# A change to a kernel

A Trainium2 kernel in raw Bass. Each change is traced through the code before it is run; then its result is given, and at the end why.

## The inputs

From the reference program:

~~~python
D_MODEL = 1024
BATCH = 1
SEQ = 1024
DEPTH = 2
DEC_BATCH = 8
DEC_SEQ = 8
PAST_LEN = 1024
PAGE_SIZE = 128
N_A_LAYERS = DEPTH // 2
N_B_LAYERS = DEPTH - N_A_LAYERS
N_HEADS = 16
HEAD_DIM = D_MODEL // N_HEADS
CONV_WIDTH = 3
D_FF = -(-8 * D_MODEL // (3 * 256)) * 256
PLE_DIM = 256
Q_BLOCK = 128
EPS = 1e-6
FORGET_BIAS_INIT = 3.0
kernel_name = "yoco_shortconv_forgetting_attn_step"
_drawn_inputs = setup_inputs
def setup_inputs(seed: int = 0) -> dict:
    key = jax.random.key(seed)
    ks = jax.random.split(key, 28)
    n_pages = PAST_LEN // PAGE_SIZE
    n_used = DEC_BATCH * n_pages
    n_pool = n_used + n_used // 4
    def nrm(k, shape, scale):
        return jax.random.normal(k, shape, jnp.float32) * scale
    return {
        'x_prompt': nrm(ks[0], (BATCH, SEQ, D_MODEL), 1.0),
        'x_sample': nrm(ks[1], (DEC_BATCH, DEC_SEQ, D_MODEL), 1.0),
        'state_conv': nrm(ks[2], (N_A_LAYERS, DEC_BATCH, CONV_WIDTH - 1, D_MODEL), 1.0),
        'cache_k': nrm(ks[3], (n_pool, PAGE_SIZE, N_HEADS, HEAD_DIM), 1.0),
        'cache_v': nrm(ks[4], (n_pool, PAGE_SIZE, N_HEADS, HEAD_DIM), 1.0),
        'cache_logf': jax.nn.log_sigmoid(FORGET_BIAS_INIT + nrm(ks[5], (n_pool, PAGE_SIZE, N_HEADS), 1.0)),
        'page_table': jax.random.permutation(ks[6], n_pool)[:n_used].reshape(DEC_BATCH, n_pages).astype(jnp.int32),
        'p_prompt': nrm(ks[7], (DEPTH, BATCH, SEQ, PLE_DIM), 1.0),
        'p_sample': nrm(ks[8], (DEPTH, DEC_BATCH, DEC_SEQ, PLE_DIM), 1.0),
        'norm_g': 1.0 + nrm(ks[9], (DEPTH, 4, D_MODEL), 0.02),
        'w_in': nrm(ks[10], (N_A_LAYERS, D_MODEL, 3 * D_MODEL), D_MODEL ** -0.5),
        'w_conv': nrm(ks[11], (N_A_LAYERS, CONV_WIDTH, D_MODEL), CONV_WIDTH ** -0.5),
        'w_out': nrm(ks[12], (N_A_LAYERS, D_MODEL, D_MODEL), D_MODEL ** -0.5),
        'g_kv': 1.0 + nrm(ks[13], (D_MODEL,), 0.02),
        'w_k': nrm(ks[14], (D_MODEL, D_MODEL), D_MODEL ** -0.5),
        'w_v': nrm(ks[15], (D_MODEL, D_MODEL), D_MODEL ** -0.5),
        'w_f': nrm(ks[16], (D_MODEL, N_HEADS), D_MODEL ** -0.5),
        'b_f': FORGET_BIAS_INIT + nrm(ks[17], (N_HEADS,), 0.1),
        'w_q': nrm(ks[18], (N_B_LAYERS, D_MODEL, D_MODEL), D_MODEL ** -0.5),
        'w_o': nrm(ks[19], (N_B_LAYERS, D_MODEL, D_MODEL), D_MODEL ** -0.5),
        'w_gate': nrm(ks[20], (DEPTH, D_MODEL, D_FF), D_MODEL ** -0.5),
        'w_up': nrm(ks[21], (DEPTH, D_MODEL, D_FF), D_MODEL ** -0.5),
        'w_down': nrm(ks[22], (DEPTH, D_FF, D_MODEL), D_FF ** -0.5),
        'w_ple': nrm(ks[23], (DEPTH, PLE_DIM, D_MODEL), PLE_DIM ** -0.5),
        'w_ple_gate': nrm(ks[24], (DEPTH, D_MODEL, D_MODEL), D_MODEL ** -0.5),
    }
def setup_inputs(seed=0):
    import zlib
    import numpy as np
    out = dict(_drawn_inputs(seed))
    spreads = {}
    factors = {'g_kv': 2.74}
    for name, (base, spread) in spreads.items():
        noise = np.random.default_rng([zlib.crc32(name.encode()), seed]).standard_normal(out[name].shape)
        drawn = base * np.exp(spread * noise) if base else spread * noise
        out[name] = __import__('jax').numpy.asarray(drawn.astype(out[name].dtype))
    for name, factor in factors.items():
        out[name] = (out[name] * factor).astype(out[name].dtype)
    return out
~~~

## The kernel

This version passes the check below. Parts that the changes do not touch are left out, as marked.

~~~python
from contextlib import ExitStack
import concourse.bass as bass
from concourse import mybir
F32 = mybir.dt.float32
F32R = mybir.dt.float32r
I32 = mybir.dt.int32
ALU = mybir.AluOpType
ACT = mybir.ActivationFunctionType
AX_X = mybir.AxisListType.X
ds = bass.ds
P = 128
D = 1024
C = D // P
SEQ = 1024
NB, NQ = 8, 8
NS = NB * NQ
T = SEQ + NS
H, DH = 16, 64
# ... lines 19 to 25 left out
NT = len(TILES)
TOKB = [(128 * i, 128) for i in range(8)] + [(SEQ, NS)]
NTB = len(TOKB)
# ... lines 29 to 31 left out
SLAB0, BLK0 = {}, {}
_s = _b = 0
for _name, _ns, _nb in STAGES:
    SLAB0[_name], BLK0[_name] = _s, _b
    _s, _b = _s + _ns, _b + _nb
SLABS, BLKS = _s, _b
RAWS = 2
HLS = 2
# ... lines 40 to 48 left out
ROW_G, ROW_KV, ROW_CONV, ROW_STATE, NVEC = 0, 8, 9, 12, 28
REG = C * T * 4
B0 = 16640
A_H, A_XH, A_XL, A_Y, A_G = (B0 + i * REG for i in range(5))
A_RAW = B0 + 5 * REG
A_WH = A_RAW + RAWS * 4096
A_WL = A_WH + HLS * 4096
A_STG = A_WL + HLS * 4096
A_MISC = A_STG + 8192
def trunk(nc, ins, outs):
# ... lines 59 to 63 left out
    kT_dram = nc.dram_tensor("kT_scratch", [D, T], F32).ap()
    fsum_dram = nc.dram_tensor("fsum_scratch", [2, H, SEQ], F32R).ap()
    def sb(name, shape, dt, off):
        return nc.alloc_sbuf_tensor_at(name, shape, dt, offset=off)
# ... lines 68 to 72 left out
    vT = sb("vT", [P, C, T], F32, A_Y)
    qo = sb("qo", [P, C, T], F32, A_G)
# ... lines 75 to 114 left out
    ident = misc("ident", [P, P])
# ... lines 116 to 124 left out
    lf = misc("lf", [P, NTB, H])
    bf = misc("bf", [H, 1])
    ptab = misc("ptab", [1, NB * NPG], I32)
    segm = misc("segm", [H, NS])
    one16 = misc("one16", [H, 1])
    fsum_new = misc("fsum_new", [H, NS])
    conv_rows = sb("conv_rows", [2 + 2 * NB, D], F32, A_STG)
    fz = sb("fz", [H, T], F32, A_G + 6 * T * 4)
    flog = sb("flog", [H, T], F32, A_G + 7 * T * 4)
    k_raw = sb("k_raw", [P, SEQ], F32, A_RAW + 4096)
    q_raw = sb("q_raw", [P, SEQ], F32, A_WH + 4096)
    k_hh = [sb(f"k_hh{i}", [P, SEQ], F32R, A_XH + 16384 * i) for i in range(2)]
# ... lines 137 to 153 stand in the diff
    sprob = sb("sprob", [P, NK + NS], F32, A_Y)
    o_rows = sb("o_rows", [P, 2 * P], F32, A_WL + 4096)
    sstat = sb("sstat", [P, 8], F32, A_Y + 4704)
    kpage = [sb(f"kpage{i}", [P, D], F32, A_Y + 4736 + 4096 * i) for i in range(4)]
    k_newT = sb("k_newT", [P, C, NS], F32, A_Y + 21120)
    lf_page = sb("lf_page", [P, NPG, H], F32, A_Y + 23168)
    nexpand = sb("nexpand", [H, P], F32, A_Y + 23680)
    qsel = sb("qsel", [NQ, P], F32, A_Y + 24192)
# ... lines 162 to 171 left out
    with ExitStack() as ctx:
        psum = ctx.enter_context(nc.psum_tensor("psum", [P, 8, 512], F32))
        def sem(name):
            return ctx.enter_context(nc.semaphore(name))
        def acc(b, t):
            return psum[:, 3 * (b % 2) + t, 0:TILES[t][1]]
        raw_landed = [sem(f"raw_landed{i}") for i in range(RAWS)]
        hi_ready = sem("hi_ready")
        lo_ready = sem("lo_ready")
        slab_used = sem("slab_used")
        acc_ready = sem("acc_ready")
        acc_free = sem("acc_free")
        consts = sem("consts")
# ... lines 185 to 189 left out
        rows_stored = [sem(f"rows_stored{i}") for i in range(2)]
# ... lines 191 to 207 left out
        kT_stored = sem("kT_stored")
        wf_landed, wf_hi_s, wf_lo_s = sem("wf_landed"), sem("wf_hi_s"), sem("wf_lo_s")
        f_acc, f_z = sem("f_acc"), sem("f_z")
        f_act, f_step = sem("f_act"), sem("f_step")
        f_stored = sem("f_stored")
        f_tr = sem("f_tr")
# ... lines 214 to 226 stand in the diff
        vpage_landed = [sem(f"vpage_landed{i}") for i in range(NPG)]
        lfpage_landed = sem("lfpage_landed")
        qbd_zero, qbd_ready = sem("qbd_zero"), sem("qbd_ready")
# ... lines 230 to 236 left out
        passed = sem("passed")
        block = ctx.enter_context(nc.Block())
        TR_X, TR_K, TR_V, TR_Y = 0, NTB, 2 * NTB, 3 * NTB
        ROWS0 = {TR_K: 0, TR_V: NTB - 8, TR_Y: NTB + 1}
        QBS = (7, 6, 1, 0, 5, 4, 3, 2)
        NI = len(QBS)
        NITEMS, NPAIRS = NI * H, NI * H // 2
        NG, HEADG = [], 0
# ... lines 245 to 254 left out
        def s_view(i):
            nk = (QBS[i % NI] + 1) * P
            b = S_AT[i % NI]
            return psum[:, b, 0:nk] if nk <= 512 else psum[:, b:b + 2, :].rearrange("p a b -> p (a b)")[:, 0:nk]
        def groups(i):
            nb = QBS[i % NI] + 1
            g = HEADG * (i // NI) + NG[i % NI]
# ... lines 262 to 271 stand in the diff
            if isinstance(b, int) and b == 0:
                return 13, 7, 6
            return b * 21 + 10, b * 11 + 5, b * 10 + 5
# ... lines 275 to 279 left out
        def _(sp):
            def cols(w, c0, n=P, k=C):
                return w[:, ds(c0, n)].rearrange("(k p) n -> p k n", p=P)
            def load(n, slot, src, k, width):
                if isinstance(n, int) and n < RAWS:
                    pass
                else:
                    sp.wait_ge(lo_ready, n + 1)
                sp.dma_start(raw[slot][:, :].rearrange("p (k n) -> p k n", k=k), src)\
                    .then_inc(raw_landed[slot], 16)
            def plain(name, w, skip=0, take=C):
                for m in range(skip, take):
                    load(SLAB0[name] + m, m % 2, cols(w, m * P), C, P)
# ... lines 293 to 317 left out
            def ple(layer):
                rows = w_ple[layer].rearrange("(k p) n -> p k n", p=P)
                for u in range(2):
                    load(SLAB0[f"pp{layer}"] + u, u, rows[:, :, u * 512:(u + 1) * 512], 2, 512)
                plain(f"pg{layer}", w_ple_gate[layer])
            ffn("ffn0", 0)
            ple(0)
            plain("k", w_k)
            plain("q", w_q[0])
            plain("v", w_v)
# ... lines 328 to 333 stand in the diff
                for pg in range(NPG):
                    sp.wait_ge(kpage_used, b * NPG + (pg + 1))
                    page = sp.value_load(ptab[0:1, ds(b * NPG + pg, 1)], min_val=0, max_val=POOL - 1)
                    sp.dma_start(kpage[pg % 4][:, :], k_pages[ds(page, 1)].rearrange("o t d -> (o t) d"))\
                        .then_inc(kpage_landed[pg % 4], 16)
            sp.wait_ge(so_taken, 4 * NB)
            plain("o", w_o[0], 1)
# ... lines 341 to 343 left out
        def _(pool):
            def mask(t, pattern, base, cm, op=ALU.is_ge, fill=MASKED):
                pool.affine_select(out=t, in_=t, compare_op=op, fill=fill, base=base, pattern=pattern,
                                   channel_multiplier=cm).then_inc(consts, 1)
            for tb, (t0, n) in enumerate(TOKB):
                dst = x_nat[:, tb, :] if tb < 8 else xs_nat[:, :]
                src = x_prompt[0, t0:t0 + n, :] if tb < 8 else x_sample.rearrange("b t d -> (b t) d")
                if tb == 3:
                    for r0, n_, s in ((ROW_G, 8, norm_g.rearrange("l k d -> (l k) d")),
# ... lines 353 to 355 left out
                        pool.dma_start(vec_nat[r0:r0 + n_, :], s).then_inc(vec_landed, 16)
                pool.dma_start(dst, src).then_inc(x_landed[tb], 16)
                if tb == 0:
                    pool.memset(ident[:, :], 0.0).then_inc(consts, 1)
                    pool.memset(ones[:, :], 1.0).then_inc(consts, 1)
                    pool.memset(eps_c[:, :], EPS).then_inc(consts, 1)
                    pool.wait_ge(consts, 3)
# ... lines 363 to 369 left out
            def ffn(layer, y_free):
                pool.wait_ge(rb_used, y_free)
                pool.memset(y[:, :, :], 0.0).then_inc(y_zero, 1)
                pool.wait_ge(acc_ready, NT * (BLK0[f"pp{layer}"] - C))
# ... lines 374 to 378 left out
            def store_rows(tr0, prompt, sample):
                for tb, (t0, n) in enumerate(TOKB):
# ... lines 381 to 384 left out
                    pool.dma_start(dst, rows_out[r % 2][0:n, :]).then_inc(rows_stored[r % 2], 16)
            pool.wait_ge(acc_free, ACCS + NT * (BLK0["k"] + 8))
            pool.dma_start(kT_dram.rearrange("(c p) t -> p c t", p=P), y[:, :, :]).then_inc(kT_stored, 16)
            pool.wait_ge(f_step, 2)
            pool.dma_start(logf_prompt[0].rearrange("(b p) h -> p b h", p=P), lf[:, 0:8, :])\
                .then_inc(f_stored, 16)
            pool.dma_start(logf_sample.rearrange("b t h -> (b t) h"), lf[P - NS:P, 8, :]).then_inc(f_stored, 16)
            store_rows(TR_K, k_prompt[0].rearrange("t h d -> t (h d)"), k_sample.rearrange("b t h d -> (b t) (h d)"))
            pool.wait_ge(wf_lo_s, 1)
            pool.memset(causal[:, :], 0.0).then_inc(consts, 1)
            pool.wait_ge(consts, 5)
            mask(causal[:, :], [[-1, P]], 0, 1)
            pool.wait_ge(f_step, 7)
# ... lines 398 to 437 stand in the diff
                if tb < 8:
                    pool.dma_start(v_prompt[0, t0:t0 + n].rearrange("t h d -> t (h d)"), v_keys[:, tb, :])\
                        .then_inc(v_stored, 16)
                else:
                    pool.dma_start(v_sample.rearrange("b t h d -> (b t) (h d)"), rows_out[NTB % 2][0:n, :])\
                        .then_inc(rows_stored[NTB % 2], 16)
            v_pages = cache_v.rearrange("n t h d -> n t (h d)")
            def load_lf(b):
                for pg in range(NPG):
                    page = pool.value_load(ptab[0:1, ds(b * NPG + pg, 1)], min_val=0, max_val=POOL - 1)
                    pool.dma_start(lf_page[:, pg, :], cache_logf[ds(page, 1)].rearrange("o t h -> (o t) h"))\
                        .then_inc(lfpage_landed, 16)
            def load_v(b):
                for pg in range(NPG):
                    pool.wait_ge(spv_done, b * (NPG + 1) + (pg + 1))
# ... lines 453 to 458 stand in the diff
            pool.wait_ge(consts, 9)
            mask(nexpand[:, :], [[1, H], [0, NQ]], 0, -1, ALU.not_equal, -1.0)
            mask(qsel[:, :], [[0, H], [1, NQ]], 0, -1, ALU.not_equal, 1.0)
            mask(wmask[:, :], [[1, 120]], -56, 0)
            pool.wait_ge(consts, 12)
            mask(wmask[:, :], [[-1, 120]], 56, 1)
            for r in range(2):
                pool.wait_ge(rows_stored[r], 16 * 5)
            for i in range(2):
                pool.memset(qdiag[i][:, :, :], 0.0).then_inc(qbd_zero, 1)
            pool.dma_start(k_newT[:, :, :], kT_dram[:, SEQ:T].rearrange("(c p) t -> p c t", p=P))\
                .then_inc(new_landed, 16)
# ... lines 471 to 483 stand in the diff
            with pool.Fori(0, NB - 1) as b:
                pool.wait_ge(cum_ready, b + 1)
                pool.sem_inc(passed, 1)
# ... lines 487 to 491 left out
            pool.wait_ge(rows_stored[0], 16 * (NTB + 1))
            pool.wait_ge(rows_stored[1], 16 * NTB)
# ... lines 494 to 496 left out
        def _(act_e):
            A = nc.scalar.activation
            def hi(n2, slot, gain=None):
                act_e.wait_ge(raw_landed[slot], n2 * 16 + 16)
                act_e.wait_ge(slab_used, n2 * 2 + (slot + 1))
                if gain is None:
                    A(w_hi[slot][:, :], raw[slot][:, :], ACT.Copy).then_inc(hi_ready, 1)
# ... lines 504 to 508 left out
            def hi_run(n, count, gain=None):
                for j in range(n, n + count):
                    hi(j // 2, j % 2, gain)
# ... lines 512 to 627 left out
            def ple(layer):
# ... lines 629 to 640 left out
                for m in range(C):
# ... lines 642 to 644 left out
                    for t, (t0, n) in enumerate(TILES):
                        q = (layer * C + m) * NT + t
                        act_e.wait_ge(acc_ready, NT * (b0 + 2 * m + 1) + t + 1)
                        if q >= NT:
                            act_e.wait_ge(ple_added, q + 1 - NT)
                        A(act[:, t0:t0 + n], acc(b0 + 2 * m + 1, t), ACT.Sigmoid).then_inc(ple_sig, 1)
# ... lines 651 to 664 left out
            hi_run(SLAB0["q"], 1, ROW_G + 4)
            act_e.wait_ge(f_z, NT)
            A(flog[:, :], fz[:, :], ACT.Abs).then_inc(f_act, 1)
            act_e.wait_ge(f_act, 1)
            A(flog[:, :], flog[:, :], ACT.Exp, scale=-1.0).then_inc(f_act, 1)
            act_e.wait_ge(f_act, 2)
            A(flog[:, :], flog[:, :], ACT.Ln, bias=ones[0:H, :]).then_inc(f_act, 1)
            for m in range(C):
# ... lines 673 to 698 stand in the diff
                        act_e.wait_ge(pt_ready, g + 1)
                        if i >= 4:
# ... lines 701 to 719 stand in the diff
                act_e.wait_ge(st_ready, count)
                A(kT[pg // 4][:, 0:4, (pg % 4) * P:(pg % 4 + 1) * P],
                  psum[:, 4, :].rearrange("p (c t) -> p c t", c=4), ACT.Copy).then_inc(st_act, 1)
            def sample_exps(b, par):
                act_e.wait_ge(ss_max, b + 1)
                A(sprob[:, 0:NK], psum[:, 2 * par:2 * par + 2, :].rearrange("p a b -> p (a b)"), ACT.Exp,
                  bias=sstat[:, 2:3], accum_out=sstat[:, 3:4]).then_inc(ss_exp, 1)
                A(sprob[:, NK:NK + NS], psum[:, 6, 0:NS], ACT.Exp,
                  bias=sstat[:, 2:3], accum_out=sstat[:, 4:5]).then_inc(ss_exp, 1)
            def sample_probT(b, count):
                act_e.wait_ge(spv_done, b * (NPG + 1) + NPG + 1)
                act_e.wait_ge(st_ready, count + 1)
                A(sprobT[:, 0:4, :], psum[:, 4, :].rearrange("p (c t) -> p c t", c=4), ACT.Copy).then_inc(st_act, 1)
                act_e.wait_ge(st_ready, count + 3)
                A(sprobT[0:NS, 8, :], psum[0:NS, 4, 0:P], ACT.Copy).then_inc(st_act, 1)
            def out_back(b):
                act_e.wait_ge(so_tr, b + 1)
                cols = ds(b * NQ + SEQ, NQ)
                for i in range(2):
                    A(qo_pairs(0, DH, i, cols), po_pairs(0, DH, i), ACT.Copy).then_inc(so_taken, 1)
            def next_in(b, count):
# ... lines 741 to 743 left out
                A(lf_pageT[:, 0:512], psum[0:H, 4, :], ACT.Copy).then_inc(st_act, 1)
# ... lines 745 to 782 left out
        def _(dve):
# ... lines 784 to 786 left out
            def lo(n2, slot, gain=None):
# ... lines 788 to 791 left out
                else:
                    for c in range(C):
                        part = slice(c * P, (c + 1) * P)
# ... lines 795 to 873 left out
            with dve.Fori(0, C // 2) as i:
                for u in range(2):
                    m = i * 2 + u
                    mm = ds(m, 1)
# ... lines 878 to 882 left out
                    def after(k):
# ... lines 884 to 935 left out
            def plain(name, dst, gain_next, scale=None, gain=None, squares=None, after=None, two=False):
                n0, b0 = SLAB0[name], BLK0[name]
                for m in range(C):
                    if two and m == 0:
                        pass
                    elif m < C - 1:
                        lo_run(n0 + m + 1, 1, gain)
                    elif gain_next != "none":
                        lo_run(n0 + m + 1, 1, gain_next)
                    for t, (t0, n) in enumerate(TILES):
                        tile_ready(b0 if two and m < 2 else b0 + m, t, t == NT - 1, two and m < 2,
                                   1 if two and m == 1 else 0)
                        if scale is None:
                            V.tensor_copy(dst[:, m, t0:t0 + n], acc(b0 + m, t)).then_inc(acc_free, 1)
                        else:
                            V.tensor_scalar(dst[:, m, t0:t0 + n], acc(b0 + m, t), scale, None, ALU.mult)\
                                .then_inc(acc_free, 1)
                    if squares and m > 1:
                        add_squares(squares, m - 1)
                    if after:
                        after(m)
                if squares:
                    add_squares(squares, C - 1)
# ... lines 959 to 1060 left out
            for t, (t0, n) in enumerate(TILES):
                dve.wait_ge(f_acc, t + 1)
                V.tensor_scalar(fz[:, t0:t0 + n], psum[0:H, 6 + t % 2, 0:n], bf[:, 0:1], None, ALU.add).then_inc(f_z, 1)
            dve.wait_ge(f_act, 3)
            V.scalar_tensor_tensor(flog[:, :], fz[:, :], 0.0, flog[:, :], ALU.min, ALU.subtract)\
                .then_inc(f_step, 1)
            def key_row(m):
                if m == 0:
                    dve.wait_ge(f_tr, 1)
                    V.tensor_copy(lf[:, :, :], psum[:, 6, 0:NTB * H].rearrange("p (b n) -> p b n", b=NTB))\
                        .then_inc(f_step, 1)
                row(TR_K, m, 7)
            plain("q", qo, ROW_KV, scale=SCALE, gain=ROW_G + 4, after=key_row)
            row(TR_K, 8, 7)
            V.memset(segm[:, :], 1.0).then_inc(f_step, 1)
            V.memset(one16[:, :], 1.0).then_inc(f_step, 1)
# ... lines 1077 to 1097 stand in the diff
                V.reduce_max(nmx[:, i % 4:i % 4 + 1], s_view(i), AX_X, negate=True).then_inc(s_max, 1)
            def take_probT(i):
                for g, kb, nb in groups(i):
                    if g % 2:
                        dve.wait_ge(pt_ready, g + 1)
                        if i >= 4:
# ... lines 1104 to 1133 stand in the diff
                dve.wait_ge(st_ready, count)
                dve.sem_inc(kpage_used, 1)
                V.tensor_copy(kT[pg // 4][:, 4:8, (pg % 4) * P:(pg % 4 + 1) * P],
                              psum[:, 5, :].rearrange("p (c t) -> p c t", c=4)).then_inc(st_dve, 1)
            def queries(b, par):
                cols = ds(b * NQ + SEQ, NQ)
                qd = qdiag[par][:, :, :].rearrange("p (j i) n -> p j i n", i=2)
                for i in range(2):
                    copy(qd[0:DH, :, i, 16 * i:16 * i + NQ], qo_pairs(0, DH, i, cols)).then_inc(qbd_ready, 1)
                    copy(qd[DH:P, :, i, 16 * i + NQ:16 * i + 2 * NQ], qo_pairs(DH, P, i, cols)).then_inc(qbd_ready, 1)
            def sample_max(b, par):
# ... lines 1145 to 1147 left out
                V.reduce_max(sstat[:, 1:2], psum[:, 6, 0:NS], AX_X, negate=True).then_inc(sp_step, 1)
                dve.wait_ge(sp_step, b * 4 + 2)
                V.tensor_tensor(sstat[:, 2:3], sstat[:, 0:1], sstat[:, 1:2], ALU.min).then_inc(ss_max, 1)
            def row_sums(b):
                dve.wait_ge(ss_exp, b * 2 + 4)
                V.tensor_tensor(sstat[:, 5:6], sstat[:, 3:4], sstat[:, 4:5], ALU.add).then_inc(sp_step, 1)
                dve.wait_ge(sp_step, b * 4 + 3)
                V.reciprocal(sstat[:, 6:7], sstat[:, 5:6]).then_inc(sp_step, 1)
            def sample_out(b, count):
# ... lines 1157 to 1160 left out
                V.tensor_scalar(o_rows[:, :], psum[:, 7, 0:2 * P], sstat[:, 6:7], None, ALU.mult).then_inc(so_rows, 1)
            def out_back(b):
                dve.wait_ge(so_tr, b + 1)
                cols = ds(b * NQ + SEQ, NQ)
                for i in range(2):
                    copy(qo_pairs(DH, P, i, cols), po_pairs(DH, P, i)).then_inc(so_taken, 1)
# ... lines 1167 to 1227 left out
        def _(pe):
            M = nc.tensor.matmul
# ... lines 1230 to 1233 left out
            def slab(n, slot):
                pe.wait_ge(lo_ready, n + (RAWS + 1))
            def tile_in_parts(blocks, xh, xl, xs0, t):
# ... lines 1237 to 1244 left out
                for out, slot in blocks:
# ... lines 1246 to 1248 left out
                    ins.then_inc(acc_ready, 1)
# ... lines 1250 to 1255 left out
            def block8(blk, par, slot, xh, xl, xs0=None):
                for t, (t0, n) in enumerate(TILES):
# ... lines 1258 to 1263 left out
                        ins = three(acc(par, t), w_hi[slot][:, k], w_lo[slot][:, k],
                                    xh[:, c, t0:t0 + n], xl[:, c, t0:t0 + n], c == 0, c == C - 1)
                    ins.then_inc(acc_ready, 1)
# ... lines 1267 to 1274 stand in the diff
                    for half in range(2):
                        for c in range(4):
                            ins = src_of(tb, t0, n, half, c, 2 * (g % 3) + half)
                        ins.then_inc(tr_ready, 1)
            def norm(name, seq):
                all_ones = ones[:, 0:1].broadcast_to([P, P])
                for k, (kind, t) in enumerate(seq):
# ... lines 1282 to 1286 left out
                    if kind == "post" or name == "n_kv":
                        pe.wait_ge(psq_added, 7 * PQ[name] + 7)
                        M(out, all_ones, SSUM[name][:, t0:t0 + n], start=True, stop=True).then_inc(post_sum, 1)
                        continue
                    for j in range(4):
# ... lines 1292 to 1294 left out
                        M(out, all_ones, sqp[q % 2][:, 1, 0:n], start=False, stop=j == 3).then_inc(sq_used, 1)
            pe.sem_inc(sq_used, 2)
            pe.wait_ge(consts, 4)
# ... lines 1298 to 1317 left out
            def plain(name, xh, xl, xs0=None, after=None, two=False, start=0):
                if two:
                    first_two(SLAB0[name], BLK0[name], xh, xl, xs0)
                for m in range(2 if two else start, C):
                    slab(SLAB0[name] + m, m % 2)
                    block8(BLK0[name] + m, m, m % 2, xh, xl, xs0)
                    if after:
                        after(m)
# ... lines 1326 to 1425 left out
            def key_row(tb):
                g, (t0, n) = TR_K + tb, TOKB[tb]
                if tb == 0:
                    pe.wait_ge(f_step, 1)
# ... lines 1430 to 1432 left out
                    ins.then_inc(f_tr, 1)
                    pe.wait_ge(f_step, 2)
# ... lines 1435 to 1438 left out
                        ins = out_of(y)(tb, t0, n, half, c, 6 + half)
                    ins.then_inc(tr_ready, 1)
            pe.wait_ge(acc_free, ACCS + NT * (BLK0["k"] + 8))
# ... lines 1442 to 1447 stand in the diff
                pe.wait_ge(tr_dve, TR_V)
                for tb in range(8):
                    ins = nc.tensor.transpose(psum[0:H, 6 + tb // 4, (tb % 4) * P:(tb % 4 + 1) * P], lf[:, tb, :],
                                              ident[:, :])
                    if tb % 4 == 3:
# ... lines 1453 to 1463 stand in the diff
                if i % NI == 0:
                    pe.wait_ge(aug_landed[hh], 32 * (g // 2 + 1))
                    pe.wait_ge(low_split, 2 * g + 2)
                if i >= S_BACK[i % NI]:
                    pe.wait_ge(exp_done, i - S_BACK[i % NI] + 1)
                qs = slice(qb * P, (qb + 1) * P)
                for part in range((qb + 4) // 4):
# ... lines 1471 to 1474 left out
                    M(out, q_hl[hh][:, qs], k_hh[hh][:, k0:k1], start=True, stop=False)
                    M(out, q_high[hh][:, qs], k_low[hh][:, k0:k1], start=False, stop=not diag)
                    if diag:
                        M(psum[:, b + part, k1 - k0 - P:k1 - k0], ident_r[:, :], causal_r[:, :], start=False,
                          stop=True).then_inc(s_ready, 1)
            def transpose_probs(i):
                pe.wait_ge(exp_done, i + 1)
# ... lines 1482 to 1509 stand in the diff
                if i + 2 < NITEMS:
                    scores(i + 2)
# ... lines 1512 to 1523 stand in the diff
                pe.wait_ge(kpage_landed[pg % 4], b * 32 + 16 * (pg // 4 + 1))
                for half in range(2):
                    pe.wait_ge((st_act, st_dve)[half], (na, nv)[half] + 1)
                    for c in range(4):
                        f0 = (4 * half + c) * P
                        ins = nc.tensor.transpose(psum[:, 4 + half, c * P:(c + 1) * P], kpage[pg % 4][:, f0:f0 + P],
                                                  ident[:, :])
# ... lines 1531 to 1651 left out
    arrays, ins, outs = {}, [], []
# ... lines 1653 to 1661 left out
~~~

## The check

Each version is built for the chip and then run in the instruction-level simulator with its race detector on. The run must end, and the outputs must be finite and agree with the reference within bounds. A version can fail by a data race, a semaphore race, a deadlock, NaN or inf, wrong values, a read of memory that it has not written, or a refusal by the build. The simulator fills memory that was never written with NaN and refuses most reads of bytes that still belong to an earlier tile. The race detector takes semaphore waits and drains, with what follows from them, as order. Queue order serves between TensorE's matmuls and transposes, except in the row-tile case below; on another engine it does not order a compute instruction's write after an earlier compute instruction's read, whatever the distance. It also counts as data races, when nothing orders them, two engines on one PSUM bank and 32-partition quadrant, reads included; two matmuls from different row tiles of one tiling mode into one bank and quadrant; and two Pool instructions in which different Q7 cores both read or both write the same 16 partitions, the cores being counted from each operand's start partition. A wait on an engine's compute instruction covers its earlier compute instructions. Most reads of SBUF or PSUM bytes last written under another tensor's name are refused, padding included.

## Change 1, to the kernel above

~~~diff
--- before.py
+++ after.py
@@ -137,17 +137,17 @@
     k_low = [sb(f"k_low{i}", [DH + 4, SEQ], F32R, A_XH + 16384 * i + 4096) for i in range(2)]
     q_hl = [sb(f"q_hl{i}", [P, SEQ], F32R, A_XH + 16384 * i + 8192) for i in range(2)]
     q_high = [sb(f"q_high{i}", [DH + 4, SEQ], F32R, A_XH + 16384 * i + 12288) for i in range(2)]
-    fsum = sb("fsum", [H, SEQ], F32, A_XH + 16384)
-    fsum_hi = sb("fsum_hi", [H, SEQ], F32R, A_XH + 16384 + 8192)
-    fsum_lo = sb("fsum_lo", [H, SEQ], F32R, A_XH + 16384 + 4096)
+    fsum = sb("fsum", [H, SEQ], F32, A_STG)
+    fsum_hi = sb("fsum_hi", [H, SEQ], F32R, A_STG + 4096)
+    fsum_lo = sb("fsum_lo", [H, SEQ], F32R, A_STG)
     prob = [sb(f"prob{i}", [P, SEQ], F32, A_Y + 4736 + 4096 * i) for i in range(2)]
     probT = [sb(f"probT{i}", [P, 8, P], F32, off) for i, off in
              enumerate((A_Y, A_Y + 12928, A_Y + 17024, A_Y + 29792))]
     v_keys = sb("v_keys", [P, 8, D], F32, A_XL)
     nmx = sb("nmx", [P, 8], F32, A_Y + 4608)
-    rsum = sb("rsum", [P, 8], F32, A_Y + 4640)
-    rinv = sb("rinv", [P, 4, 1], F32, A_Y + 4672)
-    rinv_row = sb("rinv_row", [P, P], F32, A_Y + 4096)
+    rsum = sb("rsum", [P, 2 * 8], F32, A_Y + 4096)
+    rinv = sb("rinv", [P, 2 * 8, 1], F32, A_Y + 4160)
+    rinv_row = sb("rinv_row", [P, 512], F32, A_XL + 32768)
     NK = NPG * PAGE
     kT = [sb(f"kT{i}", [P, C, 512], F32, A_XH + 16384 * i) for i in range(2)]
     v_page = sb("v_page", [P, NPG, D], F32, A_XL)
@@ -214,13 +214,14 @@
         fs_stored = sem("fs_stored")
         v_stored = sem("v_stored")
         aug_one, mask_ready = sem("aug_one"), sem("mask_ready")
-        head_landed = sem("head_landed")
+        head_landed = [sem(f"head_landed{i}") for i in range(2)]
+        head_raw_landed = sem("head_raw_landed")
         aug_landed = [sem(f"aug_landed{i}") for i in range(2)]
         low_split = sem("low_split")
         s_ready, s_max, exp_done = sem("s_ready"), sem("s_max"), sem("exp_done")
         pt_ready, pt_act, pt_dve = sem("pt_ready"), sem("pt_act"), sem("pt_dve")
         pv_done, rinv_s, o_taken = sem("pv_done"), sem("rinv_s"), sem("o_taken")
-        rinv_row_ready = sem("rinv_row_ready")
+        rinv_spread, rinv_row_ready = sem("rinv_spread"), sem("rinv_row_ready")
         tab_landed = sem("tab_landed")
         new_landed = sem("new_landed")
         kpage_landed = [sem(f"kpage_landed{i}") for i in range(4)]
@@ -262,10 +263,8 @@
             return [(g, 0, nb)] if nb <= 4 else [(g, 0, 4), (g + 1, 4, nb - 4)]
         def groups_through(i):
             return groups(i)[-1][0] + 1
-        def o_view(u):
-            return psum[DH * u:DH * u + DH, 7, 0:P]
-        def rinv_view(u):
-            return psum[DH * u:DH * u + DH, 7, P:2 * P]
+        def o_view(u, qb):
+            return psum[DH * u:DH * u + DH, 7, P * (qb // 2):P * (qb // 2) + P]
         def ready(blk, t, two=False, second=0):
             return blk * NT + (2 * t + second + 1 if two else second * NT + t + 1)
         def st_before(b):
@@ -328,6 +327,14 @@
             plain("o", w_o[0], 0, 1)
             sp.dma_start(ptab[:, :], page_table.rearrange("(o b) n -> o (b n)", o=1)).then_inc(tab_landed, 16)
             sp.wait_ge(tab_landed, 16)
+            sp.wait_ge(acc_ready, NT * (BLK0["v"] + 8))
+            sp.wait_ge(kT_stored, 16)
+            for g in range(H):
+                hh, mm = g % 2, g // 2
+                if g:
+                    sp.wait_ge(low_split, 2 * g)
+                sp.dma_start(k_raw[0:DH, :], kT_dram[DH * g:DH * g + DH, 0:SEQ]).then_inc(head_raw_landed, 16)
+                sp.dma_start(q_raw[DH:P, :], qo[DH * hh:DH * hh + DH, mm, 0:SEQ]).then_inc(head_raw_landed, 16)
             sp.wait_ge(pv_done, NPAIRS)
             k_pages = cache_k.rearrange("n t h d -> n t (h d)")
             with sp.Fori(0, NB) as b:
@@ -398,40 +405,40 @@
             pool.dma_start(fsum_dram[0], fsum_hi[:, :]).then_inc(fs_stored, 16)
             pool.dma_start(fsum_dram[1], fsum_lo[:, :]).then_inc(fs_stored, 16)
             pool.wait_ge(kT_stored, 16)
-            pool.wait_ge(aug_one, 5)
-            def load_head(hp, hh):
-                keys = kT_dram[ds(hp * P + DH * hh, DH), 0:SEQ]
-                queries = qo[DH * hh:DH * hh + DH, ds(hp, 1), 0:SEQ].rearrange("p o t -> p (o t)")
-                pool.dma_start(k_raw[0:DH, :], keys).then_inc(head_landed, 16)
-                pool.dma_start(q_raw[DH:P, :], queries).then_inc(head_landed, 16)
+            pool.wait_ge(acc_ready, NT * (BLK0["v"] + 8))
+            def load_head(g):
+                hh, mm = g % 2, g // 2
+                keys = kT_dram[DH * g:DH * g + DH, 0:SEQ]
+                queries = qo[DH * hh:DH * hh + DH, mm, 0:SEQ]
+                if g > 1:
+                    pool.wait_ge(s_ready, NI * (g - 1))
                 for half in range(2):
                     part = slice(DH * half, DH * half + DH)
-                    pool.dma_start(k_hh[hh][part, :], keys).then_inc(head_landed, 16)
-                    pool.dma_start(q_hl[hh][part, :], queries).then_inc(head_landed, 16)
-                pool.dma_start(q_high[hh][0:DH, :], queries).then_inc(head_landed, 16)
-            def low_parts(hp, hh):
-                pool.wait_ge(head_landed, hp * 224 + 112 * (hh + 1))
-                pool.sem_inc(passed, 1)
+                    pool.dma_start(k_hh[hh][part, :], keys).then_inc(head_landed[hh], 16)
+                    pool.dma_start(q_hl[hh][part, :], queries).then_inc(head_landed[hh], 16)
+                pool.dma_start(q_high[hh][0:DH, :], queries).then_inc(head_landed[hh], 16)
+            def load_rows(g):
+                for t, r in ((k_low, DH), (q_high, DH + 2)):
+                    pool.dma_start(t[g % 2][r:r + 2, :], fsum_dram[:, g, :]).then_inc(aug_landed[g % 2], 16)
+            def low_parts(g):
+                hh = g % 2
+                pool.wait_ge(head_raw_landed, 32 * (g + 1))
+                pool.wait_ge(head_landed[hh], 80 * (g // 2 + 1))
                 nc.gpsimd.tensor_tensor(k_low[hh][0:DH, :], k_raw[0:DH, :], k_hh[hh][0:DH, :].bitcast(F32), ALU.subtract)\
                     .then_inc(low_split, 1)
-                pool.wait_ge(low_split, hp * 4 + (2 * hh + 1))
-                pool.sem_inc(passed, 1)
+                pool.wait_ge(low_split, 2 * g + 1)
                 nc.gpsimd.tensor_tensor(q_hl[hh][DH:P, :], q_raw[DH:P, :], q_hl[hh][DH:P, :].bitcast(F32), ALU.subtract)\
                     .then_inc(low_split, 1)
-            def load_rows(hp, hh):
-                for t, r in ((k_low, DH), (q_high, DH + 2)):
-                    pool.dma_start(t[hh][r:r + 2, :], fsum_dram[:, ds(hp * 2 + hh, 1), :]
-                                   .rearrange("a o t -> a (o t)")).then_inc(aug_landed[hh], 16)
-            load_head(0, 0)
+                pool.wait_ge(low_split, 2 * g + 2)
+            load_head(0)
+            load_head(1)
+            pool.wait_ge(consts, 6)
+            pool.wait_ge(aug_one, 5)
             pool.wait_ge(fs_stored, 32)
-            load_rows(0, 0)
-            load_rows(0, 1)
-            pool.wait_ge(consts, 6)
-            low_parts(0, 0)
-            pool.wait_ge(low_split, 2)
-            load_head(0, 1)
-            low_parts(0, 1)
-            pool.wait_ge(low_split, 4)
+            load_rows(0)
+            load_rows(1)
+            low_parts(0)
+            low_parts(1)
             for tb, (t0, n) in enumerate(TOKB):
                 pool.wait_ge(tr_act, TR_V + tb + 1)
                 pool.wait_ge(tr_dve, TR_V + tb + 1)
@@ -453,6 +460,9 @@
                     page = pool.value_load(ptab[0:1, ds(b * NPG + pg, 1)], min_val=0, max_val=POOL - 1)
                     pool.dma_start(v_page[:, pg, :], v_pages[ds(page, 1)].rearrange("o t d -> (o t) d"))\
                         .then_inc(vpage_landed[pg], 16)
+            load_head(2)
+            load_rows(2)
+            low_parts(2)
             pool.memset(nexpand[:, :], 0.0).then_inc(consts, 1)
             pool.memset(qsel[:, :], 0.0).then_inc(consts, 1)
             pool.memset(wmask[:, :], 0.0).then_inc(consts, 1)
@@ -471,13 +481,11 @@
             pool.dma_start(v_new[:, :], v_sample.rearrange("b t h d -> (b t) (h d)")).then_inc(new_landed, 16)
             pool.wait_ge(tab_landed, 16)
             load_lf(0)
-            with pool.Fori(1, H // 2) as hp:
-                for hh in range(2):
-                    pool.wait_ge(low_split, hp * 4 + 2 * hh)
-                    pool.wait_ge(s_ready, hp * 16 + (8 * hh - 8))
-                    load_head(hp, hh)
-                    load_rows(hp, hh)
-                    low_parts(hp, hh)
+            pool.wait_ge(qbd_zero, 2)
+            for g in range(3, H):
+                load_head(g)
+                load_rows(g)
+                low_parts(g)
             pool.wait_ge(pv_done, NPAIRS)
             pool.wait_ge(pt_ready, HEADG * H)
             pool.wait_ge(v_stored, 16 * 8)
@@ -673,26 +681,30 @@
                 hi_run(SLAB0["q"] + m + 1, 1, ROW_G + 4 if m < C - 1 else ROW_KV)
                 row(TR_K, m, 6)
             row(TR_K, 8, 6)
-            hi_run(SLAB0["v"] + 1, 7, ROW_KV)
+            hi_run(SLAB0["v"] + 1, 3, ROW_KV)
+            act_e.wait_ge(f_step, 6)
+            act_e.wait_ge(rows_stored[1], 16 * 4)
+            A(fsum_hi[:, :], fsum[:, :], ACT.Copy).then_inc(f_act, 1)
+            hi_run(SLAB0["v"] + 4, 4, ROW_KV)
             hi_run(SLAB0["o"], 1)
             act_e.wait_ge(acc_free, ACCS + NT * (BLK0["v"] + 8))
             act_e.wait_ge(aug_one, 1)
             for hh in range(2):
                 A(k_low[hh][DH:DH + 4, :], k_raw[DH:DH + 4, :], ACT.Copy).then_inc(aug_one, 1)
                 A(q_high[hh][DH:DH + 4, :], k_raw[DH:DH + 4, :], ACT.Copy, scale=-1.0).then_inc(aug_one, 1)
-            act_e.wait_ge(f_step, 6)
-            A(fsum_hi[:, :], fsum[:, :], ACT.Copy).then_inc(f_act, 1)
             act_e.wait_ge(consts, 6)
             A(causal_r[:, :], causal[:, :], ACT.Copy).then_inc(mask_ready, 1)
             A(ident_r[:, :], ident[:, :], ACT.Copy).then_inc(mask_ready, 1)
             for tb in range(NTB):
+                if tb == 8:
+                    act_e.wait_ge(fs_stored, 32)
                 row(TR_V, tb)
             def exps(i):
                 act_e.wait_ge(s_max, i + 1)
                 if i >= 2:
                     act_e.wait_ge(pt_ready, groups_through(i - 2))
                 A(prob[i % 2][:, 0:(QBS[i % NI] + 1) * P], s_view(i), ACT.Exp, bias=nmx[:, i % 4:i % 4 + 1],
-                  accum_out=rsum[:, i % 4:i % 4 + 1]).then_inc(exp_done, 1)
+                  accum_out=rsum[:, i % 16:i % 16 + 1]).then_inc(exp_done, 1)
             def take_probT(i):
                 for g, kb, nb in groups(i):
                     if g % 2 == 0:
@@ -701,19 +713,19 @@
                             act_e.wait_ge(pv_done, i // 2 - 1)
                         A(probT[i % 4][:, kb:kb + nb, :], psum[:, 5, 0:nb * P].rearrange("p (c t) -> p c t", c=nb),
                           ACT.Copy).then_inc(pt_act, 1)
-            def take_rinv(p):
-                act_e.wait_ge(pv_done, p + 1)
-                if p:
-                    act_e.wait_ge(o_taken, p)
-                A(rinv_row[:, :], psum[:, 7, P:2 * P], ACT.Copy).then_inc(rinv_row_ready, 1)
+            def take_rinv(g):
+                act_e.wait_ge(rinv_spread, g + 1)
+                if g:
+                    act_e.wait_ge(o_taken, g)
+                A(rinv_row[:, :], psum[:, 5, :], ACT.Copy).then_inc(rinv_row_ready, 1)
             exps(0)
             for i in range(NITEMS):
                 if i + 1 < NITEMS:
                     exps(i + 1)
                 take_probT(i)
-                if i % 2 and i > 1:
-                    take_rinv(i // 2 - 1)
-            take_rinv(NPAIRS - 1)
+                if i % NI == 0 and i:
+                    take_rinv(i // NI - 1)
+            take_rinv(H - 1)
             act_e.sem_inc(st_act, 1 + 2)
             act_e.sem_inc(ss_exp, 2)
             def page_half(pg, count):
@@ -1077,21 +1089,28 @@
             dve.wait_ge(f_step, 4)
             V.memset(segm[:, :].rearrange("p (b t) -> p b t", b=NB)[:, :, 0:1], 0.0).then_inc(f_step, 1)
             dve.wait_ge(kT_stored, 16)
-            plain("v", vT, None, gain=ROW_KV)
-            dve.wait_ge(f_tr, 3)
-            dve.wait_ge(f_step, 5)
-            V.tensor_tensor_scan(fsum[:, :], one16[:, :].broadcast_to([H, SEQ]),
-                                 psum[0:H, 6:8, :].rearrange("p a b -> p (a b)"), 0.0,
-                                 ALU.mult, ALU.add).then_inc(f_step, 1)
-            dve.wait_ge(f_step, 6)
-            V.memset(k_raw[DH:DH + 4, :], 1.0).then_inc(aug_one, 1)
-            dve.wait_ge(f_act, 4)
-            V.tensor_tensor(fsum_lo[:, :], fsum[:, :], fsum_hi[:, :].bitcast(F32), ALU.subtract)\
-                .then_inc(f_step, 1)
-            dve.wait_ge(f_tr, 4)
-            V.tensor_tensor_scan(fsum_new[:, :], segm[:, :], psum[0:H, 5, P - NS:P], 0.0, ALU.mult, ALU.add)\
-                .then_inc(f_step, 1)
+            def forget_sums(m):
+                if m == 1:
+                    dve.wait_ge(f_tr, 3)
+                    dve.wait_ge(f_step, 5)
+                    dve.wait_ge(rows_stored[0], 16 * 5)
+                    V.tensor_tensor_scan(fsum[:, :], one16[:, :].broadcast_to([H, SEQ]),
+                                         psum[0:H, 6:8, :].rearrange("p a b -> p (a b)"), 0.0,
+                                         ALU.mult, ALU.add).then_inc(f_step, 1)
+                elif m == 4:
+                    dve.wait_ge(f_act, 4)
+                    V.tensor_tensor(fsum_lo[:, :], fsum[:, :], fsum_hi[:, :].bitcast(F32), ALU.subtract)\
+                        .then_inc(f_step, 1)
+                    dve.wait_ge(f_tr, 4)
+                    V.tensor_tensor_scan(fsum_new[:, :], segm[:, :], psum[0:H, 6, P - NS:P], 0.0, ALU.mult, ALU.add)\
+                        .then_inc(f_step, 1)
+                elif m == 6:
+                    dve.wait_ge(lo_ready, RAWS + SLAB0["v"] + 8)
+                    V.memset(k_raw[DH:DH + 4, :], 1.0).then_inc(aug_one, 1)
+            plain("v", vT, None, gain=ROW_KV, after=forget_sums)
             for tb in range(NTB):
+                if tb == 8:
+                    dve.wait_ge(fs_stored, 32)
                 row(TR_V, tb)
             def maxes(i):
                 dve.wait_ge(s_ready, i + 1)
@@ -1104,30 +1123,30 @@
                             dve.wait_ge(pv_done, i // 2 - 1)
                         V.tensor_copy(probT[i % 4][:, kb:kb + nb, :],
                                       psum[:, 6, 0:nb * P].rearrange("p (c t) -> p c t", c=nb)).then_inc(pt_dve, 1)
-            def inverse(p):
-                dve.wait_ge(exp_done, 2 * p + 2)
-                c = 2 * (p % 2)
-                V.reciprocal(rinv[:, c:c + 2, 0], rsum[:, c:c + 2]).then_inc(rinv_s, 1)
-            def normed(p):
-                dve.wait_ge(rinv_row_ready, p + 1)
-                head = 2 * p // NI
-                r0 = DH * (head % 2)
+            def inverse(g):
+                dve.wait_ge(exp_done, NI * (g + 1))
+                c = NI * (g % 2)
+                V.reciprocal(rinv[:, c:c + NI, 0], rsum[:, c:c + NI]).then_inc(rinv_s, 1)
+            def normed(g):
+                dve.wait_ge(pv_done, NI // 2 * (g + 1))
+                dve.wait_ge(rinv_row_ready, g + 1)
+                r0 = DH * (g % 2)
                 for u in range(2):
-                    qb = QBS[(2 * p + u) % NI]
-                    ins = V.tensor_tensor(qo[r0:r0 + DH, head // 2, qb * P:qb * P + P], o_view(u),
-                                          rinv_row[DH * u:DH * u + DH, :], ALU.mult)
+                    ins = V.tensor_tensor(qo[r0:r0 + DH, g // 2, 0:SEQ].rearrange("p (j i n) -> p j i n", j=4, i=2)[:, :, 1 - u, :],
+                                          psum[DH * u:DH * u + DH, 7, :].rearrange("p (j n) -> p j n", j=4),
+                                          rinv_row[DH * u:DH * u + DH, :].rearrange("p (j n) -> p j n", j=4), ALU.mult)
                 ins.then_inc(o_taken, 1)
             maxes(0)
             maxes(1)
             for i in range(NITEMS):
                 if i + 2 < NITEMS:
                     maxes(i + 2)
+                if i % NI == 1 and i > 1:
+                    normed(i // NI - 1)
                 take_probT(i)
-                if i % 2 and i > 1:
-                    normed(i // 2 - 1)
-                if i % 2:
-                    inverse(i // 2)
-            normed(NPAIRS - 1)
+                if i % NI == NI - 1:
+                    inverse(i // NI)
+            normed(H - 1)
             dve.sem_inc(st_dve, 1 + 1)
             dve.sem_inc(kpage_used, 4)
             def page_half(pg, count):
@@ -1267,8 +1286,6 @@
             def transposes_in(tr0, src_of):
                 for tb, (t0, n) in enumerate(TOKB):
                     g = tr0 + tb
-                    if g == TR_V + 2:
-                        pe.wait_ge(f_step, 8)
                     if g >= 3:
                         pe.wait_ge(tr_act, g - 2)
                         pe.wait_ge(tr_dve, g - 2)
@@ -1442,6 +1459,9 @@
             plain("q", xs_hi, xs_lo, after=key_row)
             key_row(8)
             def forget_rows(m):
+                if m == 3:
+                    pe.wait_ge(f_step, 6)
+                    nc.tensor.transpose(psum[0:H, 6, 0:P], lf[:, 8, :], ident[:, :]).then_inc(f_tr, 1)
                 if m:
                     return
                 pe.wait_ge(tr_act, TR_V)
@@ -1453,11 +1473,11 @@
                         ins.then_inc(f_tr, 1)
             plain("v", xs_hi, xs_lo, after=forget_rows)
             pe.wait_ge(acc_free, ACCS + NT * (BLK0["v"] + 8))
-            nc.tensor.transpose(psum[0:H, 5, 0:P], lf[:, 8, :], ident[:, :]).then_inc(f_tr, 1)
             transposes_in(TR_V, out_of(vT))
             pe.wait_ge(tr_act, TR_Y)
             pe.wait_ge(tr_dve, TR_Y)
             pe.wait_ge(mask_ready, 2)
+            pe.wait_ge(f_step, 8)
             def scores(i):
                 g, qb = i // NI, QBS[i % NI]
                 hh, b = g % 2, S_AT[i % NI]
@@ -1482,28 +1502,35 @@
                 for g, kb, nb in groups(i):
                     if g >= 2:
                         pe.wait_ge((pt_act, pt_dve)[g % 2], g // 2)
+                    if i % NI == 1 and i > 1 and g % 2 == 0:
+                        pe.wait_ge(rinv_row_ready, i // NI)
                     for c in range(nb):
                         ins = nc.tensor.transpose(psum[:, 5 + g % 2, c * P:(c + 1) * P],
                                                   prob[i % 2][:, (kb + c) * P:(kb + c + 1) * P], ident[:, :])
                     ins.then_inc(pt_ready, 1)
             def outputs(p):
                 head = 2 * p // NI
-                if p >= 1:
-                    pe.wait_ge(o_taken, p)
+                if p % (NI // 2) == 0 and p:
+                    pe.wait_ge(o_taken, head)
                 through = groups_through(2 * p + 1)
                 pe.wait_ge(pt_act, (through + 1) // 2)
                 pe.wait_ge(pt_dve, through // 2)
-                nb = [QBS[(2 * p + u) % NI] + 1 for u in range(2)]
-                for c in range(nb[0]):
+                qb = [QBS[(2 * p + u) % NI] for u in range(2)]
+                for c in range(qb[0] + 1):
                     for u in range(2):
-                        if c < nb[u]:
-                            M(o_view(u), v_keys[:, c, DH * head:DH * head + DH], probT[(2 * p + u) % 4][:, c, :],
-                              start=c == 0, stop=c == nb[u] - 1)
-                pe.wait_ge(rinv_s, p + 1)
-                for u in range(2):
-                    ins = M(rinv_view(u), rinv[:, 2 * (p % 2) + u, :].broadcast_to([P, DH]), ident[:, :],
-                            start=True, stop=True)
+                        if c <= qb[u]:
+                            ins = M(o_view(u, qb[u]), v_keys[:, c, DH * head:DH * head + DH], probT[(2 * p + u) % 4][:, c, :],
+                                    start=c == 0, stop=c == qb[u])
                 ins.then_inc(pv_done, 1)
+            def spread(g):
+                pe.wait_ge(rinv_s, g + 1)
+                pe.wait_ge(pt_act, HEADG // 2 * (g + 1) + (1 if g < H - 1 else 0))
+                for k in range(0, NI, 2):
+                    for u in range(2):
+                        qb = QBS[k + u]
+                        ins = M(psum[DH * u:DH * u + DH, 5, P * (qb // 2):P * (qb // 2) + P],
+                                rinv[:, NI * (g % 2) + k + u, :].broadcast_to([P, DH]), ident[:, :], start=True, stop=True)
+                ins.then_inc(rinv_spread, 1)
             scores(0)
             scores(1)
             for i in range(NITEMS):
@@ -1512,12 +1539,15 @@
                 transpose_probs(i)
                 if i % 2 == 0 and i:
                     outputs(i // 2 - 1)
+                if i % NI == 0 and i:
+                    spread(i // NI - 1)
             outputs(NPAIRS - 1)
+            spread(H - 1)
             pe.sem_inc(st_ready, 3)
             pe.sem_inc(spv_done, NPG + 1)
             pe.wait_ge(pt_act, HEADG * H // 2)
             pe.wait_ge(pt_dve, HEADG * H // 2)
-            pe.wait_ge(o_taken, NPAIRS)
+            pe.wait_ge(o_taken, H)
             pe.wait_ge(consts, 13)
             pe.wait_ge(new_landed, 32)
             def page(b, pg, na, nv):
~~~

### Trace

1. Hunks in order.
   - Layout: fsum and fsum_lo move to A_STG, fsum_hi to A_STG+4096, rsum and rinv (16 columns) to A_Y+4096/4160, rinv_row (512 columns) to A_XL+32768.
   - Semaphores: head_landed is split per hh; head_raw_landed and rinv_spread are new.
   - Views: o_view takes qb and picks a column of bank 7.
   - SP: loads k_raw and q_raw per head.
   - Pool: loads and low parts go through g, unrolled; head 2 is earlier.
   - ACT: fsum_hi sits between V slabs; rsum is indexed i%16; take_rinv runs per head from bank 5.
   - DVE: forget sums run inside plain("v"); inverse and normed run per head.
   - PE: the f_step 8 wait moves, the lf block 8 transpose goes to bank 6, outputs is per column, spread is new.

2. Bytes. REG = 8·1088·4 = 34816. v_keys takes 32768 of A_XL and rinv_row 2048, ending exactly at 34816. probT[0] ends at A_Y+4096, rsum at 4160, rinv at 4224, nmx starts at 4608. A_STG holds 8192, and the two fsum pieces take 4096 each. Lines 162 to 171 are left out, so other tenants of A_XL+32768 cannot be checked.

3. Do the fsum buffers overwrite rows still being stored? K rows 0..8 alternate from ROWS0 = 0, so slot 0 has five stores and slot 1 four. DVE waits `rows_stored[0], 16 * 5` and ACT `rows_stored[1], 16 * 4`. The next staging user is V row 8 (index 9, slot 1), and both engines wait `fs_stored, 32` at `tb == 8`. Closed on both ends.

4. Does fsum_lo over fsum lose data? It is one elementwise subtraction at identical addresses. ACT's read is covered by `f_act, 4`, which also carries f_step 6. The DMA reads wait for f_step 7. The values survive.

5. Order inside plain("v"). f_tr is 1 after keys and 3 after forget_rows(0). DVE at m=1 has freed both its accumulators and waits f_tr 3 and the K stores, all independent of later V blocks. ACT has done hi for v1..v3, enough for lo v+2 at m=1 and v+3 at m=2. After f_step 6 it writes fsum_hi and goes on to v4, needed by DVE at m=3. PE after block 3 waits f_step 6, then transposes into bank 6 with f_tr 4. DVE at m=4 waits f_act 4 and f_tr 4. No cycle. Accumulators use banks 0..5, so bank 6 is free; the scan that read it ended at f_step 6. TR_V transposes use banks 0..5 too, and `f_step, 8` precedes scores, before bank 6 gets probabilities.

6. The memset of k_raw at m=6 sits on raw[1]. `lo_ready, RAWS + SLAB0["v"] + 8` is exactly the count after lo of v+7, the last slot 1 slab; hi of it came earlier. The single "o" slab uses slot 0. SP writes k_raw[0:64] only, after acc_ready for all V blocks, when w_hi[1] (q_raw's bytes) is no longer read by PE. Rows 64..67 that ACT copies are disjoint.

7. SP and Pool per head. For g=0 SP issues two DMAs, count 32; Pool waits 32. For g=1 SP waits low_split 2, i.e. both subtractions of head 0. For g=15 it waits 30, and Pool waits 512. head_landed[hh] gains 5·16 = 80 per head: g=2 waits 160. The Trainium skill's page on DMA warns that two in-flight transfers sharing a semaphore can fill each other's count; here the next set on a semaphore starts only after the previous full count was waited for. aug_landed gets 32 per head, and load_rows(2) follows s_ready 8, which PE reached after aug_landed[0] 32.

8. Can load_head(2) in its earlier place block? It waits s_ready 8, PE's scores of head 0. Those need low_split 2, aug rows, v_keys and the ordinary chain, not the later Pool masks. load_head(3) waits 16, and head 1 needs low_split 4 and its own aug rows, already issued, and the ordinary chain. For g=15 the wait is 112, through head 13, the last user of slot 1.

9. Pool cores. Low parts use start partitions 0 and 64, so different cores touch the same partitions. Each subtraction is followed by a low_split wait; `consts, 6` precedes the first, and `qbd_zero, 2` separates the qdiag memsets and the earlier masks from head 3. Closed.

10. Query source. F32-to-F32R loads stay on Pool, where the skill's DMA page puts casts; the plain F32 copies go on SP. normed(g) writes only head g's slice of qo, after head g's scores, hence after its raw and rounded loads landed. Later heads read other slices.

11. PSUM bank 7. Pairs (7,6), (1,0), (5,4), (3,2) take columns 3, 0, 2, 1, with u=0 on partitions 0..63 and u=1 on 64..127. Each pair's `start` clears bits over the whole bank in its quadrants. Does that ruin finished columns? The skill's PSUM page says only bits are cleared, not data, and earlier pairs are complete. At p=4 PE waits o_taken 1, so DVE's read of head 0 is done.

12. Bank 5. Each head has 2+2+1+1+2+2+1+1 = 12 groups, so parity is stable. At i=8 PE transposes groups 12 and 13, runs outputs(3), then spread(0), which waits pt_act 7: group 12 has left bank 5. At i=9 the even group 14 waits rinv_row_ready 1. For g=15 the wait is 96, all even groups. ACT takes group 12 before take_rinv(0), so it supplies what spread waits for.

13. Cycle at i=9? DVE issues maxes(11), then normed(0), needing pv_done 4 (PE at i=8) and rinv_row_ready 1 (ACT at i=8). PE at i=10 waits o_taken 1 in outputs(4), which needs nothing later. ACT take_rinv(1) at i=16 needs o_taken 1. The last is take_rinv(15) with o_taken 15, from DVE at i=121. S_BACK's values are left out, but the score order is unchanged.

14. Reuse of rsum and rinv: exps(16) writes column 0 after s_max 17, issued by DVE after inverse(0) at i=7. inverse(2) needs exp_done 24, hence scores PE issued long after spread(0). Both hold.

15. Indexing in normed: qb = 2j+i, and u=0 carries odd blocks, matching `1 - u`; column j = qb//2 matches both banks. Shapes are [64,4,128] each, with one PSUM and one SBUF input, legal on DVE. rinv_row is fully written, as spread covers all 8 blocks.

16. Handover: the page transposes write bank 5, now last read by ACT. `o_taken, H` needs normed(15), which waited rinv_row_ready 16. sprob covers rsum and rinv bytes only after those reads and is written before it is read.

17. Forecast: no fault is found on the printed lines. The riskiest access is spread's write to bank 5 beside ACT's probability copies, closed by `pe.wait_ge(pt_act, ...)` before it and `rinv_row_ready` after. What remains is unseen: tenants of the moved addresses and any hidden wait on o_taken.

Verdict before the run: it passes the check (chance of passing: 85 in 100).

### Result

The version passed the check. It also gave the right result on a Trainium2 chip.

## Why change 1 passed

A near version failed with a semaphore race:

~~~text
SemaphoreRace: Pool (I-908) waits for semaphore $168 head_landed >= 80, which can be met by Pool (I-889) (incremented it to 16), Pool (I-890) (incremented it to 32), Pool (I-891) (incremented it to 48), Pool (I-892) (incremented it to 64), Pool (I-893) (incremented it to 80) and also by Pool (I-894) (incremented it to 96), Pool (I-895) (incremented it to 112), Pool (I-896) (incremented it to 128), Pool (I-897) (incremented it to 144), Pool (I-898) (incremented it to 160): on hardware the wait may pass after either.
~~~

From that version to this one:

~~~diff
--- before.py
+++ after.py
@@ -215,5 +215,6 @@
         v_stored = sem("v_stored")
         aug_one, mask_ready = sem("aug_one"), sem("mask_ready")
-        head_landed, head_raw_landed = sem("head_landed"), sem("head_raw_landed")
+        head_landed = [sem(f"head_landed{i}") for i in range(2)]
+        head_raw_landed = sem("head_raw_landed")
         aug_landed = [sem(f"aug_landed{i}") for i in range(2)]
         low_split = sem("low_split")
@@ -414,7 +415,7 @@
                 for half in range(2):
                     part = slice(DH * half, DH * half + DH)
-                    pool.dma_start(k_hh[hh][part, :], keys).then_inc(head_landed, 16)
-                    pool.dma_start(q_hl[hh][part, :], queries).then_inc(head_landed, 16)
-                pool.dma_start(q_high[hh][0:DH, :], queries).then_inc(head_landed, 16)
+                    pool.dma_start(k_hh[hh][part, :], keys).then_inc(head_landed[hh], 16)
+                    pool.dma_start(q_hl[hh][part, :], queries).then_inc(head_landed[hh], 16)
+                pool.dma_start(q_high[hh][0:DH, :], queries).then_inc(head_landed[hh], 16)
             def load_rows(g):
                 for t, r in ((k_low, DH), (q_high, DH + 2)):
@@ -423,5 +424,5 @@
                 hh = g % 2
                 pool.wait_ge(head_raw_landed, 32 * (g + 1))
-                pool.wait_ge(head_landed, 80 * (g + 1))
+                pool.wait_ge(head_landed[hh], 80 * (g // 2 + 1))
                 nc.gpsimd.tensor_tensor(k_low[hh][0:DH, :], k_raw[0:DH, :], k_hh[hh][0:DH, :].bitcast(F32), ALU.subtract)\
                     .then_inc(low_split, 1)
@@ -1547,5 +1548,5 @@
             pe.wait_ge(pt_act, HEADG * H // 2)
             pe.wait_ge(pt_dve, HEADG * H // 2)
-            pe.wait_ge(o_taken, NPAIRS)
+            pe.wait_ge(o_taken, H)
             pe.wait_ge(consts, 13)
             pe.wait_ge(new_landed, 32)
~~~

The change issues `load_head(0)` and `load_head(1)` back to back before the first landing wait. Each makes five loads of 16. With `head_landed[hh]`, head 0's 80 can come only from its own five loads; head 1's go to the other semaphore. Head 2 reuses the first one, but `load_head(2)` comes after `low_parts(0)` has waited for 80, and its own wait is `80 * (g // 2 + 1)` = 160.

The near version used one `head_landed` for both. Its message shows Pool I-908 waiting for 80 while I-889 to I-893 and I-894 to I-898 could all supply the count; these are likely head 0's and head 1's loads. The message gives the rule. The Trainium skill's DMA page explains the danger: engines finish independently, so a later transfer's increments can fill an earlier one's count. The subtraction could then read `k_hh` or `q_hl` too early.

The near version also kept `pe.wait_ge(o_taken, NPAIRS)`, 64, while `normed` now increments once per head, 16 in all. By the code that wait could never pass (not run past the race). This version waits for `H`.

Bank 5 is kept by the `pt_act` wait before `spread` (7 for head 0) and by `rinv_row_ready` before the next even group.

The trace in hindsight. Step 7 decided it: 5·16 = 80 per head, and each semaphore's next set starts only after its full count was waited for. The near run supports that reason. Step 16 covered the `o_taken, H` wait.

Step 9 is false in "so different cores touch the same partitions": the two subtractions write partitions 0 to 63 and 64 to 127, which are disjoint. Different cores meet on the same partitions only against Pool work that starts at 0 and spans the upper half, such as the `qdiag` memsets; `qbd_zero, 2` orders those.

Steps 2 and 13 left tenants of `A_XL+32768` and the values of `S_BACK` open; step 3 took the staging overlap from left-out lines. The pass shows no fault from any of them in this version.

To carry over. When loads for two buffers are put in flight together before the first landing wait, check that each increment of the same semaphore which the wait does not count is ordered after the wait or after the increments it counts. When increments become rarer, recount every wait on that semaphore.
